# A change to a kernel

A Trainium2 kernel in raw Bass. Each change is traced through the code before it is run; then its result is given, and at the end why.

## The inputs

From the reference program:

~~~python
D_MODEL = 1024
BATCH = 1
SEQ = 512
DEPTH = 1
D_CONV = D_MODEL
CONV_A_WIDTH = 3
EXPAND = 2
D_INNER = EXPAND * D_MODEL
HEAD_DIM = 64
N_HEADS = D_INNER // HEAD_DIM
N_GROUPS = 4
D_STATE = 128
SSD_CONV_WIDTH = 4
CHUNK = 128
D_XBC = D_INNER + 2 * N_GROUPS * D_STATE
D_FF = 2816
FFN_CONV_WIDTH = 3
N_IN = 2 * D_MODEL + 3 * D_CONV + D_INNER + D_XBC + N_HEADS
EPS = 1e-5
DT_MIN = 1e-3
DT_MAX = 1e-1
HGRN_KDIM = 128
HGRN_VDIM = 128
HGRN_HEADS = D_MODEL // HGRN_KDIM
HGRN_WIDTH = HGRN_HEADS * HGRN_KDIM
GLA_CHUNK = 64
SG_CHUNK = 128
SG_GROUP_CH = 128
SG_GROUPS = D_MODEL // SG_GROUP_CH
SG_WIDTH = SG_GROUPS * SG_GROUP_CH
IN_SPLITS = (HGRN_WIDTH, HGRN_WIDTH, HGRN_WIDTH, HGRN_WIDTH, HGRN_WIDTH,
             SG_WIDTH, SG_WIDTH, SG_WIDTH, D_MODEL, D_MODEL)
IN_WIDTH = 5 * HGRN_WIDTH + 3 * SG_WIDTH + 2 * D_MODEL
RMS_EPS = 1e-6
LN_EPS = 1e-5
LB_FLOOR = 1e-20
_drawn_inputs = setup_inputs
def setup_inputs(seed=0):
    out = dict(first_inputs(seed))
    for name, value in second_inputs(seed + 1).items():
        if name != "x":
            out[name + "_2"] = value
    return out
def setup_inputs(seed=0):
    import zlib
    import numpy as np
    out = dict(_drawn_inputs(seed))
    spreads = {}
    factors = {'ssd_conv_b': 3.712,
     'd_skip': 7.921,
     'ssd_norm_w': 5.303,
     'norm_ffn_w': 3.828,
     'ffn_conv_b': 5.904,
     'gnorm_w_2': 4.373,
     'ln_w_2': 6.084,
     'ln_b_2': 30.778,
     'b_s_2': 2.825}
    for name, (base, spread) in spreads.items():
        noise = np.random.default_rng([zlib.crc32(name.encode()), seed]).standard_normal(out[name].shape)
        drawn = base * np.exp(spread * noise) if base else spread * noise
        out[name] = __import__('jax').numpy.asarray(drawn.astype(out[name].dtype))
    for name, factor in factors.items():
        out[name] = (out[name] * factor).astype(out[name].dtype)
    return out
~~~

## The kernel

This version passes the check below. Parts that the changes do not touch are left out, as marked.

~~~python
from contextlib import ExitStack
import numpy as np
import concourse.bass as bass
from concourse import mybir
P = 128
T = 512
D = 1024
KT = D // P
D_INNER = 2 * D
HEADS = 32
HEAD_DIM = 64
GROUPS = 4
D_STATE = 128
D_XBC = D_INNER + 2 * GROUPS * D_STATE
D_FF = 2816
FT = D_FF // P
# ... lines 17 to 21 left out
RAW_RING = 4
HI_RING = 3
AHEAD = 2
ACCS = 3
LEVELS = (64, 32, 16, 8, 4)
# ... lines 27 to 33 left out
GATE_A, GATE_S, B_A, C_A, V_A, Z, XBC = np.cumsum([0, D, D, D, D, D, D_INNER]).tolist()
# ... lines 35 to 75 left out
PROLOGUE = ([("v", j) for j in range(KT)] + [("f", 0), ("b", 0), ("q", 0), ("i", 0), ("u", 0), ("u", 1)])
# ... lines 77 to 87 left out
VISIT = [
# ... lines 89 to 113 left out
NLEV = len(LEVEL_STEP)
# ... lines 115 to 130 left out
def fourth_uses():
    out = []
    for h in range(KT):
        if h:
            out += [("stat", h - 1)]
        out += [("mix", j) for j in MIXES[h][:1]] + [("state", h, 0)]
        out += [("state", h, 1)] + [("mix", j) for j in MIXES[h][1:]]
# ... lines 138 to 143 stand in the diff
        keys += head_blocks(h)
    keys += [("pa", j) for j in range(KT)] + [("out", j) for j in range(KT)]
    return keys
# ... lines 147 to 156 left out
def build(nc, x_in, wall, par_in, consts_in, masks_in, ws_in, bs_in, spill, running, out):
    ctx = ExitStack()
    with ctx:
        base = [-(-nc.sbuf_base // 64) * 64]
        def place(name, shape, dtype, at):
            return nc.alloc_sbuf_tensor_at(name, shape, dtype, offset=at)
        def fixed(name, shape, dtype):
            size = int(np.prod(shape[1:])) * (1 if dtype == U8 else 4)
            at = base[0]
            base[0] += -(-size // 64) * 64
            return place(name, shape, dtype, at)
        def sem(name):
            return ctx.enter_context(nc.semaphore(name))
# ... lines 170 to 174 left out
        X = fixed("X", [P, KT, T], F32)
        act_at = base[0]
        u_high = fixed("u_high", [P, KT, T], F32R)
        u_low = fixed("u_low", [P, KT, T], F32R)
        par = fixed("par", [P, NPAR], F32)
        cst = fixed("cst", [P, 5, P], F32)
        ident, ones, upper = cst[:, 0], cst[:, 1], cst[:, 2]
        identR = fixed("identR", [P, P], F32R)
        masks = fixed("masks", [P, len(LEVELS), T], U8)
        tok_at = base[0]
# ... lines 185 to 189 left out
        eps = fixed("eps", [P, 4], F32)
        w_both = fixed("w_both", [P, KT], F32)
        sums = fixed("sums", [P, T], F32)
        F = base[0]
        K = 1024
        def pcol(name, k=0):
            return par[:, PCOL[name] + k:PCOL[name] + k + 1]
        M = place("M", [P, KT, T], F32, F)
        masks_f = place("masks_f", [P, len(LEVELS), T], F32, F)
# ... lines 199 to 203 left out
        t0 = F + 48 * K
# ... lines 205 to 213 left out
        xdt = place("xdt", [P, NCH, T], F32, t0 + 10 * K)
        xdec = place("xdec", [P, NCH - 1, T], F32, t0 + 18 * K)
        seg = place("seg", [P, 2, T], F32, t0 + 24 * K)
        cexp = place("cexp", [P, 2, T], F32, t0 + 28 * K)
        zs = place("zs", [P, 4, T], F32, t0 + 32 * K)
        gsum = place("gsum", [P, GROUPS, T], F32, t0 + 40 * K)
# ... lines 220 to 225 stand in the diff
        h1_raw = place("h1_raw", [P, T], F32, F + 88 * K)
        h1_conv = place("h1_conv", [P, T], F32, F + 90 * K)
        h3_raw = place("h3_raw", [P, T], F32, F + 92 * K)
        sq = place("sq", [P, 2, T], F32, F + 96 * K)
        sq_b = place("sq_b", [P, 2, T], F32, F + 100 * K)
# ... lines 231 to 237 stand in the diff
            at = zone[0]
            zone[0] += -(-int(np.prod(shape[1:])) * 4 // 32) * 32
            return place(name, shape, dtype, at)
        VG = here("VG", [P, KT, T])
        bh_at = zone[0]
        GB = here("GB", [P, KT, T])
        b_high = place("b_high", [P, KT, T], F32R, bh_at)
        SA = place("SA", [P, KT, T], F32, bh_at)
# ... lines 246 to 251 stand in the diff
        ga_at = zone[0]
        AG = here("AG", [P, 2, 2, 2, T])
        X2 = place("X2", [P, KT, T], F32, ga_at)
        R = here("R", [P, 4, T])
# ... lines 256 to 275 left out
        ps = [ctx.enter_context(nc.psum_tensor(f"bank{k}", [P, T], F32)) for k in range(8)]
        side = ps[ACCS:]
        landed = [sem(f"landed{s}") for s in range(RAW_RING)]
        hi_done, lo_done, block_done = sem("hi_done"), sem("lo_done"), sem("block_done")
        acc_free = [sem(f"acc_free{s}") for s in range(ACCS)]
        s_par, s_cst, s_masks, s_out = sem("s_par"), sem("s_cst"), sem("s_masks"), sem("s_out")
# ... lines 282 to 288 stand in the diff
            sem(f"dt_{k}") for k in "ln acum exp done turned tok".split())
        c_tap, c_silu = sem("conv_tap"), sem("conv_silu")
        s3_done, s3_free, st_done, st_taken, s_scaled = (
            sem(f"ssd_{k}") for k in "third third_free state state_taken scaled".split())
        s_min, s_exp, s_mat, s_y, s_ytaken = (sem(f"ssd_{k}") for k in "min exp mat y ytaken".split())
# ... lines 294 to 300 stand in the diff
        v_sum, v_cent, v_sq, v_added, v_rstd = (sem(f"ln_{k}") for k in "sum cent sq added rstd".split())
        visit = sem("visit")
        mx_scaled, mx_biased, mx_split = sem("mix_scaled"), sem("mix_biased"), sem("mix_split")
        t_done, t_free, f4_done, f4_free = sem("turn_done"), sem("turn_free"), sem("fourth_done"), sem("fourth_free")
        g_soft, g_log, g_low = sem("gate_soft"), sem("gate_log"), sem("gate_low")
        x_diff, x_exp, x_pair, x_mm, x_put = (sem(f"hg_{k}") for k in "diff exp pair mm put".split())
        e_key, e_tot, e_exp, e_mul = (sem(f"edge_{k}") for k in "key tot exp mul".split())
        o_mm, o_sq, o_rstd, o_taken, ya_split, n_split = (
            sem(k) for k in "o_mm o_sq o_rstd o_taken ya_split n_split".split())
# ... lines 310 to 321 left out
        def bank(key):
            return ps[TILE[key] % ACCS]
        def wait_block(eng, key):
            eng.wait_ge(block_done, AT[key] + 1)
        def wait_taken(eng, key):
            eng.wait_ge(acc_free[TILE[key] % ACCS], TILE[key] // ACCS + 1)
        def give(ins, key):
            ins.then_inc(acc_free[TILE[key] % ACCS], 1)
        def third_bank(use):
            return side[3 * (THIRD[use] % 2)]
        def wait_third(eng, use):
            eng.wait_ge(s3_done, THIRD[use] + 1)
            wait_for(eng, s3_free, THIRD[use])
        def wait_for(eng, s, count):
            if count > 0:
# ... lines 337 to 352 stand in the diff
                sp.dma_start(out.rearrange("(k p) t -> p k t", p=P)[:, k:k + 1], X2[:, k:k + 1]).then_inc(s_out, 16)
            sp.wait_ge(s_out, KT * 16)
        @block.tensor
        def _(pe):
            def wblock(key, moving, k0=0, k1=KT, first=0, at=0, start=True, stop=True, ready=None):
                xh, xl = moving
                n = AT[key]
                acc = bank(key)
                if k0 == first:
                    if start:
                        wait_for(pe, acc_free[TILE[key] % ACCS], TILE[key] // ACCS)
                    pe.wait_ge(lo_done, n + 1)
                for k in range(k0, k1):
                    if ready:
                        pe.wait_ge(ready[0], ready[1] + k + 1)
                    for j, (w, x) in enumerate(((w_high[:, n % HI_RING], xh), (w_high[:, n % HI_RING], xl),
                                                (w_low[:, n % RAW_RING], xh))):
                        ins = pe.matmul(acc[:], w[:, k], x[:, at + k],
                                        start=start and k == first and j == 0,
                                        stop=stop and k == KT - 1 and j == 2)
                if k1 == KT:
                    ins.then_inc(block_done, 1)
            def pair_blocks(first, second, moving, ready, base, stop=True, between=None):
                for key in (first, second):
                    wait_for(pe, acc_free[TILE[key] % ACCS], TILE[key] // ACCS)
                    pe.wait_ge(lo_done, AT[key] + 1)
                xh, xl = moving
                for k in range(KT):
                    pe.wait_ge(ready, base + k + 1)
                    for key in (first, second):
                        n = AT[key]
                        for j, (w, x) in enumerate(((w_high[:, n % HI_RING], xh), (w_high[:, n % HI_RING], xl),
                                                    (w_low[:, n % RAW_RING], xh))):
                            ins = pe.matmul(bank(key)[:], w[:, k], x[:, k], start=k == 0 and j == 0,
                                            stop=stop and k == KT - 1 and j == 2)
                        if k == KT - 1:
                            ins.then_inc(block_done, 1)
                    if between and k == KT // 2:
                        between()
            def stat(summed, squared, both=False):
                for part, (total, last) in enumerate(((sums, sq), (sums_b, sq_b))[:2 if both else 1]):
                    if part == 0:
                        pe.wait_ge(n_sum, summed)
                    pe.matmul(side[part][:], ones, total[:], start=True, stop=False)
                for part, (total, last) in enumerate(((sums, sq), (sums_b, sq_b))[:2 if both else 1]):
                    if part == 0:
                        pe.wait_ge(n_sq, squared)
                    pe.matmul(side[part][:], ones, last[:, (KT - 1) % 2], start=False, stop=True).then_inc(n_stat, 1)
            def turn(use, src, chunks):
                wait_for(pe, t_free, TURN[use])
                for n, c in enumerate(chunks):
                    ins = pe.transpose(side[2][:, n * P:(n + 1) * P], src[:, c * P:(c + 1) * P], ident)
                ins.then_inc(t_done, 1)
            def sum_of(use, src):
# ... lines 407 to 427 stand in the diff
            pe.wait_ge(d_done, 1)
            for j in range(3):
                for c in range(NCH):
                    k = j * NCH + c
                    pe.transpose(side[0][:, k * HEADS:(k + 1) * HEADS], dtw[:, j, c * P:(c + 1) * P],
                                 cst[0:HEADS, 0, 0:HEADS])
# ... lines 434 to 441 left out
            def turn_ssd(use, src, silu):
                pe.wait_ge(c_silu, silu + 1)
# ... lines 444 to 463 left out
            def head_y(g, h):
                n, j = 8 * g + h, h // 2
                rows = slice(HEAD_DIM * (h % 2), HEAD_DIM * (h % 2) + HEAD_DIM)
# ... lines 467 to 501 left out
            pair_blocks(("s_out", 0, 0), ("s_out", 1, 0), (y_high, y_low), y_split, 0, stop=False,
                        between=lambda: group_sum(GROUPS - 1))
            for key in S_OUT[2:]:
                half = key[2]
                wblock(key, (y_high, y_low), at=half * KT, start=half == 0, stop=half == 1,
# ... lines 507 to 529 stand in the diff
            def level(h, n):
                at = NLEV * h + n
                pe.wait_ge(x_pair, at + 1)
                wait_for(pe, x_put, at - 1)
# ... lines 534 to 605 left out
            for h in range(KT):
                blocks = head_blocks(h)
                steps = half_steps(h)
                for c, key in enumerate(blocks):
                    moving = (b_high, b_low) if key[0] == "pb" else U
                    if key == ("pb", 0):
                        pe.wait_ge(mx_split, KT)
                    wblock(key, moving)
                    for q in steps[2 * c] + steps[2 * c + 1]:
                        step(h, q)
            for j in range(KT):
# ... lines 617 to 623 stand in the diff
        def _(act):
            link = Chain(act, astep)
            def high(n):
                if n >= NBLK:
                    return
                act.wait_ge(landed[n % RAW_RING], 16 * (n // RAW_RING) + 16)
                wait_for(act, block_done, n - HI_RING + 1)
                act.activation(w_high[:, n % HI_RING], raw[:, n % RAW_RING], ACT.Copy).then_inc(hi_done, 1)
            def ahead(key):
                high(AT[key] + AHEAD)
            def evac(key, out, func=ACT.Copy, rows=P, **kw):
                wait_block(act, key)
                give(act.activation(out, bank(key)[0:rows], func, **kw), key)
            def power(out, src, stat, scale, bias):
# ... lines 638 to 649 stand in the diff
                if second is not None:
# ... lines 651 to 669 stand in the diff
            act.wait_ge(s_par, 16)
            evac(("dt", 0), dtw[:, 3], ACT.Identity, bias=par[0:HEADS, PCOL["dt_bias"]:PCOL["dt_bias"] + 1], rows=HEADS)
# ... lines 672 to 763 left out
            def cast_y(k):
# ... lines 765 to 770 left out
                act.activation(y_high[:, k], Y[:, k], ACT.Copy).then_inc(y_cast, 1)
# ... lines 772 to 774 left out
            for m, key in enumerate(S_OUT):
# ... lines 776 to 782 left out
                if m == 0:
# ... lines 784 to 788 left out
                    evac(("gate_s", KT - 1), sig_s[:, KT - 1], ACT.Sigmoid)
                    table[0] = "sigmoid"
            for j in range(KT):
                ahead(("o", j))
# ... lines 793 to 827 stand in the diff
            act.activation(lbc[:, 1], lbc[:, 1], ACT.Ln).then_inc(lb_a, 1)
            act.activation(lbc[:, 2], lbc[:, 2], ACT.Ln).then_inc(lb_a, 1)
            def gate_abs(h):
# ... lines 831 to 833 left out
                ks = [link.mark(act.activation(g[:, d], R[:, d], ACT.Abs)) for d in range(2)]
# ... lines 835 to 844 left out
            def gate_floor(h):
                g = AG[:, h % 2, :, 1]
                ks = []
# ... lines 848 to 864 left out
            def level_exp(h, n):
                if h >= KT:
                    return
                at = NLEV * h + n
                act.wait_ge(x_diff, at + 1)
                x = XL[:, at % 3]
                act.activation(x[:, 0], x[:, 0], ACT.Exp, scale=1.0 if n == 0 else -1.0)
# ... lines 872 to 879 stand in the diff
                    act.wait_ge(v_cent, k + 1)
                    wait_for(act, v_added, k - 1)
                    act.activation(ln_sq[k % 2], VG[:, k], ACT.Square).then_inc(v_sq, 1)
                if key == ("b", 0):
                    act.wait_ge(t_done, TURN[("mean",)] + 1)
                    act.activation(ln_a[:], side[2][:], ACT.Copy, scale=1.0 / D).then_inc(t_free, 1)
# ... lines 886 to 888 left out
                if key == ("q", 0):
                    ks = gate_abs(0)
# ... lines 891 to 893 left out
                if key == ("i", 0):
                    ks = gate_floor(0)
# ... lines 896 to 908 left out
            def end_of_head(h):
                silu, gelu, sigmoid = VISIT[h]
                direct = head_blocks(h)[7]
                def through(key, func):
                    at = place_of(key)
# ... lines 914 to 1002 left out
            for h in range(KT):
                first = {s[0]: key for key, s in zip(head_blocks(h), block_steps(h))}
# ... lines 1005 to 1020 left out
                        act.activation(SA[:, k], SA[:, k], ACT.Sigmoid).then_inc(visit, 1)
            act.preload_act_table_set(LOG_SET)
# ... lines 1023 to 1031 stand in the diff
            tt, stt, ts, cp = dve.tensor_tensor, dve.scalar_tensor_tensor, dve.tensor_scalar, dve.tensor_copy
            def low(n):
                if n >= NBLK:
                    return
                dve.wait_ge(hi_done, n + 1)
                tt(w_low[:, n % RAW_RING], raw[:, n % RAW_RING], w_high[:, n % HI_RING].bitcast(F32),
                   ALU.subtract).then_inc(lo_done, 1)
            def ahead(key):
                low(AT[key] + AHEAD)
            def split(value, high, lowp, done):
                link(cp(high, value))
                tt(lowp, value, high.bitcast(F32), ALU.subtract).then_inc(done, 1)
            def causal(out, x, taps, bias=None):
# ... lines 1045 to 1048 left out
                for s in range(1, len(taps)):
                    ins = stt(out[:, s:], x[:, :T - s], taps[-1 - s], out[:, s:], ALU.mult, ALU.add)
                    if s < len(taps) - 1:
                        link(ins)
                return ins
            link(dve.memset(eps[:, 0:1], EPS))
# ... lines 1055 to 1097 stand in the diff
                dve.wait_ge(a_split, j + 1)
            ahead(("dt", 0))
            dve.wait_ge(d_ln, 2)
            dt, acum, dec = dtw[:, 0], dtw[:, 1], dtw[:, 2]
            link(stt(dt, dtw[:, 3], 0.0, dtw[:, 4], ALU.max, ALU.add))
# ... lines 1103 to 1107 left out
            tt(dec.rearrange("h (c t) -> h c t", t=P), a4[:, :, P - 1:P].to_broadcast([HEADS, NCH, P]), a4,
               ALU.subtract).then_inc(d_acum, 1)
# ... lines 1110 to 1118 left out
            cp(decay_b[:].rearrange("p c h -> p (c h)"), side[1][:, 0:NCH * HEADS]).then_inc(d_tok, 1)
# ... lines 1120 to 1127 left out
            def conv(g, e):
# ... lines 1129 to 1191 left out
            def beside(g, i, turn):
# ... lines 1193 to 1211 left out
                if turn == 3:
# ... lines 1213 to 1216 left out
                    rows = {27: (0, 1), 28: (2, 3)} if g < 2 else {22: (0,), 23: (1,), 25: (2,), 26: (3,)}
# ... lines 1218 to 1234 left out
            for m, key in enumerate(S_OUT):
# ... lines 1236 to 1253 left out
                for j in (0, 1) if key[1] == 1 else (key[1],):
                    done = ("s_out", j, 1)
                    wait_block(dve, done)
                    give(tt(sums[:], sig_s[:, j], bank(done)[:], ALU.mult), done)
                    wait_taken(dve, done)
# ... lines 1259 to 1304 stand in the diff
            tt(lbc[:, 1], lbr, lbr, ALU.subtract).then_inc(lb_v, 1)
            dve.wait_ge(lb_a, 1)
            link(dve.reciprocal(lbc[:, 2], lbc[:, 1]))
            link(tt(lbc[:, 1], lbc[:, 1], lbc[:, 2], ALU.mult))
            link(tt(lbc[:, 0], lbc[:, 1], lbc[:, 1], ALU.subtract))
            link(ts(lbc[:, 5], lbc[:, 0], -1.0, 1.0, ALU.mult, ALU.add))
            link(cp(lbc[:, 1], lbc[:, 5]))
            ts(lbc[:, 2], lbc[:, 0], LB_FLOOR, 2.0 ** 40, ALU.max, ALU.mult).then_inc(lb_v, 1)
# ... lines 1313 to 1318 left out
            def gate_log(h):
                g, a = AG[:, h % 2, :, 1], AG[:, h % 2, :, 0]
                ks = []
# ... lines 1322 to 1343 left out
            def diff(h, n):
                if h >= KT:
                    return
                at = NLEV * h + n
                x = XL[:, at % 3]
                wait_for(dve, x_mm, at - 2)
                if 0 < n < NLEV - 1:
                    w = LEVELS[n - 1]
                    for d in range(2):
                        ag = AG[:, h % 2, d]
                        first, step = (0, T + w) if d == 0 else (w, T - w)
# ... lines 1355 to 1365 left out
            def pair(h, n):
                if h >= KT:
                    return
                at = NLEV * h + n
                dve.wait_ge(x_exp, at + 1)
# ... lines 1371 to 1374 left out
            def put(h, n):
                at = NLEV * h + n
                dve.wait_ge(x_mm, at + 1)
                if n == 0:
                    wait_for(dve, o_mm, h)
                wait_for(dve, x_put, at)
                scores, attc = (t.rearrange("p (c t) -> p c t", c=NCH) for t in (side[at % 2][:], att[:]))
                if n == 0:
                    tt(attc, scores, cst[:, 3:4].to_broadcast([P, NCH, P]), ALU.mult).then_inc(x_put, 1)
                elif n < NLEV - 1:
                    dve.copy_predicated(att[:], masks[:, n - 1], side[at % 2][:]).then_inc(x_put, 1)
                else:
                    ahead_of = XL[:, at % 3, 0]
                    link(tt(ahead_of.rearrange("p (c t) -> p c t", c=NCH), scores,
                            cst[:, 4:5].to_broadcast([P, NCH, P]), ALU.mult))
# ... lines 1390 to 1399 stand in the diff
                    if k == KT - 1:
                        dve.sem_inc(v_sum, 1)
                def add_square(k):
                    dve.wait_ge(v_sq, k + 1)
                    if k == 1:
                        tt(mixed[:], ln_sq[0], ln_sq[1], ALU.add).then_inc(v_added, 2)
                    elif k:
                        dve.wait_ge(v_added, k)
                        tt(mixed[:], mixed[:], ln_sq[k % 2], ALU.add).then_inc(v_added, 1)
# ... lines 1409 to 1411 left out
                if key == ("b", 0):
                    dve.wait_ge(t_free, TURN[("mean",)] + 1)
                    for k in range(KT):
                        tt(VG[:, k], VG[:, k], ln_a[:], ALU.subtract).then_inc(v_cent, 1)
# ... lines 1416 to 1440 left out
            def states(h, d):
# ... lines 1442 to 1444 left out
                for k, n in enumerate(order):
                    st = side[4][:, n * P:(n + 1) * P]
# ... lines 1447 to 1513 left out
            for h in range(KT):
                first = {s[0]: key for key, s in zip(head_blocks(h), block_steps(h))}
# ... lines 1516 to 1524 left out
            for j in range(KT):
# ... lines 1526 to 1532 left out
                link(tt(n_tmp[:], n_tmp[:], VG[:, j], ALU.add))
                split(n_tmp[:], u_high[:, j], u_low[:, j], n_split)
                dve.wait_ge(n_split, j + 1)
            for j in range(KT):
# ... lines 1537 to 1543 stand in the diff
        @block.gpsimd
        def _(pool):
# ... lines 1546 to 1548 left out
            for n in range(HEADS):
                if n >= 4:
                    pool.wait_ge(s_exp, 2 * (n - 4) + 1)
                    pool.wait_ge(s_min, n - 4 + 1)
                row = running[n:n + 1, :]
# ... lines 1554 to 1559 stand in the diff
            for k in range(0, KT, 2):
                pool.dma_start(scratch[:, k:k + 2], X[:, k:k + 2]).then_inc(s_spill, 16)
            pool.wait_ge(s_spill, 16 * KT // 2)
            pool.wait_ge(o_sq, KT)
            for k in range(0, KT, 2):
                pool.dma_start(X2[:, k:k + 2], scratch[:, k:k + 2]).then_inc(s_back, 16)
# ... lines 1566 to 1578 left out
def weight_block(w, key):
    name, j = key[:2]
    w_in, w2 = w["w_in"][0], w["w_in_2"][0]
    def cut(m, at, k0=0):
        return m[k0 * P:(k0 + KT) * P, at:at + P].reshape(KT, P, P).transpose(1, 0, 2)
    first = dict(conv_c=C_A, conv_v=V_A, conv_b=B_A, gate_a=GATE_A, gate_s=GATE_S, ssd_b=XBC + D_INNER,
# ... lines 1585 to 1633 left out
    spill = nc.dram_tensor("residual", (D, T), F32, kind="Internal").ap()
# ... lines 1635 to 1639 left out
~~~

## The check

Each version is built for the chip and then run in the instruction-level simulator with its race detector on. The run must end, and the outputs must be finite and agree with the reference within bounds. A version can fail by a data race, a semaphore race, a deadlock, NaN or inf, wrong values, a read of memory that it has not written, or a refusal by the build. The simulator fills memory that was never written with NaN and refuses most reads of bytes that still belong to an earlier tile.

## Change 1, to the kernel above

~~~diff
--- before.py
+++ after.py
@@ -138,6 +138,9 @@
     out += [("stat", KT - 1)]
     return {k: n for n, k in enumerate(out)}
 TURN, FOURTH = turns(), fourth_uses()
+EARLY, MIXED, FFN_ROWS, SECOND_EARLY, SECOND = range(5)
+LATE = 2
+V_EARLY = 4
 def stream():
     keys = first_stream() + PROLOGUE
     for h in range(KT):
@@ -220,6 +223,8 @@
         rows_of = [place(f"rows{k}", [P, T], F32, at) for k, at in enumerate((acum_at, acum_at + 2 * K, F + 112 * K, F + 114 * K))]
         Btok = place("Btok", [P, NCH, P], F32, t0 + 48 * K)
         sig_s = place("sig_s", [P, KT, T], F32, t0 + 48 * K)
+        early_high = place("early_high", [P, KT, T], F32R, t0 + 16 * K)
+        early_low = place("early_low", [P, KT, T], F32R, t0 + 32 * K)
         y_low = place("y_low", [P, 2 * KT, T], F32R, act_at)
         f_high = place("f_high", [P, FT, T], F32R, F)
         f_low = place("f_low", [P, FT, T], F32R, F + 44 * K)
@@ -231,7 +236,7 @@
         scaled = place("scaled", [P, 2, T], F32, F + 104 * K)
         rs = place("rs", [P, T], F32, F + 108 * K)
         sums_b = place("sums_b", [P, T], F32, F + 110 * K)
-        rs_b = place("rs_b", [P, T], F32, F + 112 * K)
+        rs_b = place("rs_b", [P, T], F32, tok_at)
         n_tmp = place("n_tmp", [P, T], F32, tok_at)
         zone = [F]
         def here(name, shape, dtype=F32):
@@ -246,6 +251,8 @@
         bl_at = zone[0]
         UG = here("UG", [P, KT, T])
         b_low = place("b_low", [P, KT, T], F32R, bl_at)
+        n_high_rows = place("n_high_rows", [P, KT, T], F32R, bh_at)
+        n_low_rows = place("n_low_rows", [P, KT, T], F32R, bl_at)
         ya_high = place("ya_high", [P, KT, T], F32R, bl_at)
         Ya = place("Ya", [P, KT, T], F32, x_at)
         ya_low = place("ya_low", [P, KT, T], F32R, x_at)
@@ -282,7 +289,8 @@
         s_x = [sem(f"s_x{k}") for k in range(KT // 2)]
         vstep, astep = sem("vstep"), sem("astep")
         s_init, s_fin = sem("s_init"), sem("s_fin")
-        n_sq, n_odd, n_sum, n_stat, n_root, n_prod = (sem(f"norm_{k}") for k in "sq odd sum stat root prod".split())
+        n_sq, n_sum, n_stat, n_root, n_prod = (sem(f"norm_{k}") for k in "sq sum stat root prod".split())
+        v_gelu, s_moved = sem("v_gelu"), sem("s_moved")
         n_scaled, n_high, s_split = sem("norm_scaled"), sem("norm_high"), sem("s_split")
         a_used, a_split = sem("a_used"), sem("a_split")
         d_ln, d_acum, d_exp, d_done, d_turned, d_tok = (
@@ -294,7 +302,7 @@
         s_rows, s_row = sem("ssd_rows"), [sem(f"ssd_row{k}") for k in range(4)]
         z_done, y_gated, g_sq, g_sum, g_root = (sem(k) for k in "z_done y_gated g_sq g_sum g_root".split())
         y_normed, y_cast, y_split, m_split = (sem(k) for k in "y_normed y_cast y_split m_split".split())
-        f_conv, f_silu, f_used, f_split = (sem(f"mlp_{k}") for k in "conv silu used split".split())
+        f_conv, f_silu, f_split = (sem(f"mlp_{k}") for k in "conv silu split".split())
         x_added, x_scaled = sem("x_added"), sem("x_scaled")
         s_ws, s_spill, s_back = sem("s_ws"), sem("s_spill"), sem("s_back")
         lb_a, lb_v = sem("lb_a"), sem("lb_v")
@@ -337,16 +345,19 @@
                 eng.wait_ge(s, count)
         @block.sync
         def _(sp):
-            for k in range(0, KT, 2):
+            def load_x(k):
                 sp.dma_start(X[:, k:k + 2], x_in.rearrange("(k p) t -> p k t", p=P)[:, k:k + 2]).then_inc(s_x[k // 2], 16)
-                if k == 0:
-                    sp.dma_start(cst[:], consts_in).then_inc(s_cst, 16)
+            load_x(0)
             sp.dma_start(par[:], par_in).then_inc(s_par, 16)
             for n in range(NBLK):
                 if n >= RAW_RING:
                     sp.wait_ge(block_done, n - RAW_RING + 1)
                 sp.dma_start(raw[:, n % RAW_RING], wall[n].rearrange("p (k c) -> p k c", k=KT)).then_inc(landed[n % RAW_RING], 16)
-                if n == RAW_RING - 1:
+                if n == 1:
+                    for k in range(2, KT, 2):
+                        load_x(k)
+                    sp.dma_start(cst[:], consts_in).then_inc(s_cst, 16)
+                if n == 2 * RAW_RING:
                     sp.dma_start(masks_f[:], masks_in).then_inc(s_masks, 16)
             for k in range(KT):
                 sp.wait_ge(s_fin, k + 1)
@@ -407,21 +418,17 @@
                 wait_for(pe, t_free, TURN[use])
                 pe.matmul(side[2][:], ones, src, start=True, stop=True).then_inc(t_done, 1)
             U = (u_high, u_low)
-            pe.wait_ge(s_cst, 16)
-            for k in range(KT):
-                if k % 2 == 0:
-                    pe.wait_ge(n_sq, k // 2 + 1)
-                else:
-                    pe.wait_ge(n_odd, k // 2 + 1)
-                pe.matmul(side[0][:], ones, (sq if k % 2 == 0 else sq_b)[:, k // 2 % 2],
-                          start=k == 0, stop=k == KT - 1).then_inc(n_stat, 1)
-            for j in range(KT):
-                if j == 0:
-                    pair_blocks(("conv_c", j), ("conv_v", j), U, s_split, 0)
-                else:
-                    wblock(("conv_c", j), U)
-                    wblock(("conv_v", j), U)
-                wblock(("conv_b", j), U)
+            def first_norm():
+                pe.wait_ge(s_cst, 16)
+                stat(KT - 1, KT)
+            EARLY_ROWS = (early_high, early_low)
+            pair_blocks(("conv_c", 0), ("conv_v", 0), EARLY_ROWS, s_split, KT * EARLY)
+            first_norm()
+            wblock(("conv_b", 0), EARLY_ROWS)
+            for j in range(1, KT):
+                for name in ("conv_c", "conv_v", "conv_b"):
+                    wblock((name, j), EARLY_ROWS if j < LATE else U,
+                           ready=(s_split, KT * MIXED) if (name, j) == ("conv_c", LATE) else None)
             wblock(("dt", 0), U)
             for j in range(KT):
                 wblock(("gate_a", j), U)
@@ -507,23 +514,24 @@
                        ready=(y_split, KT) if key[1] == 0 else None)
             for j in range(KT):
                 wblock(("o", j), (m_high, m_low), ready=None if j else (m_split, 0))
-            stat(KT - 1, KT // 2 + KT)
-            for j in range(FT):
-                if j == 0:
-                    pair_blocks(("up1", j), ("up3", j), U, s_split, KT)
-                else:
-                    wblock(("up1", j), U)
-                    wblock(("up3", j), U)
+            pair_blocks(("up1", 0), ("up3", 0), U, s_split, KT * FFN_ROWS, between=lambda: stat(2 * (KT - 1), 2 * KT))
+            for j in range(1, FT):
+                wblock(("up1", j), U)
+                wblock(("up3", j), U)
             for j in range(KT):
                 for part in range(3):
                     k0 = 0 if part < 2 else 3 * KT - FT
                     at = part * KT if part < 2 else FT - KT
                     wblock(("down", j, part), (f_high, f_low), k0=k0, first=k0, at=at, start=part == 0, stop=part == 2,
                            ready=None if j else (f_split, at))
-            stat(2 * (KT - 1), KT // 2 + 2 * KT, both=True)
-            pair_blocks(("v", 0), ("v", 1), U, s_split, 2 * KT)
+            pair_blocks(("v", 0), ("v", 1), U, s_split, KT * SECOND_EARLY,
+                        between=lambda: stat(3 * (KT - 1), 3 * KT, both=True))
+            N = (n_high_rows, n_low_rows)
             for key in PROLOGUE[2:]:
-                wblock(key, U)
+                if key == ("u", 0):
+                    pe.wait_ge(s_moved, 16 * 4)
+                moving = U if key[0] == "u" or key in PROLOGUE[:V_EARLY] else N
+                wblock(key, moving, ready=(s_split, KT * SECOND) if key == ("v", V_EARLY) else None)
                 if key == ("f", 0):
                     pe.wait_ge(v_sum, 1)
                     sum_of(("mean",), mixed[:])
@@ -617,7 +625,7 @@
                 wblock(("pa", j), (ya_high, ya_low), ready=None if j else (ya_split, 0))
             for j in range(KT):
                 wblock(("out", j), U, ready=None if j else (n_split, 0))
-            stat(3 * (KT - 1), KT // 2 + 3 * KT)
+            stat(4 * (KT - 1), 4 * KT)
         def lbcol(k, d, h):
             return lbc[:, k, d * KT + h:d * KT + h + 1]
         @block.scalar
@@ -638,12 +646,12 @@
                 act.wait_ge(n_stat, stat)
                 link(act.activation(out[:], src, ACT.Ln, scale=scale, bias=bias))
                 act.activation(out[:], out[:], ACT.Exp, scale=-0.5).then_inc(n_root, 1)
-            def highs(n):
-                for k in range(KT):
-                    act.wait_ge(n_scaled, n * KT + k + 1)
-                    act.activation(u_high[:, k], scaled[:, k % 2], ACT.Copy).then_inc(n_high, 1)
+            def cast(n, k, out):
+                act.wait_ge(n_scaled, n * KT + k + 1)
+                act.activation(out[:, k], scaled[:, k % 2], ACT.Copy).then_inc(n_high, 1)
             def square(n, j, x, second=None):
-                act.wait_ge(x_added, n * KT + j + 1)
+                if n:
+                    act.wait_ge(x_added, (n - 1) * KT + j + 1)
                 if j > 1:
                     act.wait_ge(n_sum, n * (KT - 1) + j - 1)
                 ins = act.activation(sq[:, j % 2], x, ACT.Square)
@@ -651,19 +659,27 @@
                     ins = act.activation(sq_b[:, j % 2], x, ACT.Square, scale=second)
                 ins.then_inc(n_sq, 1)
             act.preload_act_table_set(LOG_SET)
-            for k in range(0, KT, 2):
-                act.wait_ge(s_x[k // 2], 16)
-                if k >= 4:
-                    act.wait_ge(n_stat, k - 3)
-                act.activation(sq[:, k // 2 % 2], X[:, k], ACT.Square).then_inc(n_sq, 1)
-            high(0)
+            for k in range(KT):
+                cast(EARLY, k, early_high)
+                square(0, k, X[:, k])
+                if k < 2:
+                    high(k)
+            high(2)
             act.wait_ge(s_init, 1)
-            power(rs, side[0][:], KT, 1.0 / D, eps[:, 0:1])
-            high(1)
-            highs(0)
+            power(rs, side[0][:], 1, 1.0 / D, eps[:, 0:1])
+            for k in range(2):
+                cast(MIXED, k, u_high)
+            at = 2
             for j in range(KT):
                 for c, name in enumerate(("conv_c", "conv_v", "conv_b")):
-                    ahead((name, j))
+                    if (name, j) != ("conv_c", 0):
+                        ahead((name, j))
+                    if j < LATE:
+                        if name != "conv_c":
+                            for k in range(at, min(at + 2, KT)):
+                                cast(MIXED, k, u_high)
+                            at += 2
+                        continue
                     wait_for(act, a_used, j - 1)
                     evac((name, j), stage[:, j % 2, c])
             ahead(("dt", 0))
@@ -793,35 +809,42 @@
                 if j == 0:
                     act.preload_act_table_set(LOG_SET)
                 else:
-                    square(0, j - 1, X[:, j - 1])
-            square(0, KT - 1, X[:, KT - 1])
-            power(rs, side[0][:], KT + 1, 1.0 / D, eps[:, 0:1])
-            highs(1)
+                    cast(FFN_ROWS, j - 1, u_high)
+                    square(1, j - 1, X[:, j - 1])
+            cast(FFN_ROWS, KT - 1, u_high)
+            square(1, KT - 1, X[:, KT - 1])
             for j in range(FT):
                 ahead(("up1", j))
-                wait_for(act, f_used, 2 * j - 1)
-                evac(("up1", j), h1_raw[:])
+                if j == 0:
+                    power(rs, side[0][:], 2, 1.0 / D, eps[:, 0:1])
                 ahead(("up3", j))
                 act.wait_ge(f_conv, j + 1)
                 act.activation(h1_conv[:], h1_conv[:], ACT.Silu).then_inc(f_silu, 1)
-                wait_for(act, f_used, 2 * j)
-                evac(("up3", j), h3_raw[:])
             for j in range(KT):
                 for part in range(3):
                     ahead(("down", j, part))
                 if j == 0:
                     act.preload_act_table_set(LOG_SET)
                 else:
-                    square(1, j - 1, X[:, j - 1], pcol("final_norm_w", j - 1))
-            square(1, KT - 1, X[:, KT - 1], pcol("final_norm_w", KT - 1))
-            act.wait_ge(n_stat, KT + 3)
+                    cast(SECOND_EARLY, j - 1, u_high)
+                    square(2, j - 1, X[:, j - 1], pcol("final_norm_w", j - 1))
+            cast(SECOND_EARLY, KT - 1, u_high)
+            square(2, KT - 1, X[:, KT - 1], pcol("final_norm_w", KT - 1))
+            ahead(("v", 0))
+            act.wait_ge(n_stat, 4)
             link(act.activation(rs[:], side[0][:], ACT.Ln, scale=1.0 / D, bias=eps[:, 0:1]))
             act.activation(rs_b[:], rs[:], ACT.Exp, scale=-1.0).then_inc(n_root, 1)
             link(act.activation(rs[:], rs[:], ACT.Exp, scale=-0.5))
             act.wait_ge(n_prod, 1)
             link(act.activation(rs_b[:], rs_b[:], ACT.Ln, scale=1.0 / D, bias=eps[:, 1:2]))
             act.activation(rs_b[:], rs_b[:], ACT.Exp, scale=-0.5).then_inc(n_root, 1)
-            highs(2)
+            ahead(("v", 1))
+            for k in range(4):
+                cast(SECOND, k, n_high_rows)
+            ahead(("v", 2))
+            for k in range(4, KT):
+                cast(SECOND, k, n_high_rows)
+            ahead(("v", 3))
             act.wait_ge(lb_v, 1)
             act.activation(lbc[:, 1], lbc[:, 1], ACT.Exp).then_inc(lb_a, 1)
             act.wait_ge(lb_v, 2)
@@ -872,8 +895,13 @@
                 act.activation(x[:, 1], x[:, 1], ACT.Exp, scale=-1.0 if n == 0 else 1.0).then_inc(x_exp, 1)
             ks = None
             for c, key in enumerate(PROLOGUE):
-                ahead(key)
-                if c:
+                if c >= V_EARLY:
+                    ahead(key)
+                if c == V_EARLY:
+                    for k in range(V_EARLY):
+                        wait_taken(act, ("v", k))
+                        act.activation(VG[:, k], VG[:, k], ACT.Gelu_apprx_tanh).then_inc(v_gelu, 1)
+                elif c > V_EARLY:
                     before = PROLOGUE[c - 1]
                     evac(before, place_of(before), ACT.Gelu_apprx_tanh if before[0] == "v" else ACT.Copy)
                 def ln_square(k):
@@ -1023,9 +1051,9 @@
             for j in range(KT):
                 ahead(("out", j))
                 if j:
-                    square(2, j - 1, X2[:, j - 1])
-            square(2, KT - 1, X2[:, KT - 1])
-            power(rs, side[0][:], KT + 4, 1.0 / D, eps[:, 1:2])
+                    square(3, j - 1, X2[:, j - 1])
+            square(3, KT - 1, X2[:, KT - 1])
+            power(rs, side[0][:], 5, 1.0 / D, eps[:, 1:2])
         @block.vector
         def _(dve):
             link = Chain(dve, vstep)
@@ -1055,43 +1083,81 @@
             link(dve.memset(eps[:, 1:2], RMS_EPS))
             link(dve.memset(eps[:, 3:4], -0.5 * float(np.log(P))))
             dve.memset(eps[:, 2:3], LN_EPS).then_inc(s_init, 1)
-            for k in range(1, KT, 2):
-                dve.wait_ge(s_x[k // 2], 16)
-                if k >= 5:
-                    dve.wait_ge(n_stat, k - 3)
-                tt(sq_b[:, k // 2 % 2], X[:, k], X[:, k], ALU.mult).then_inc(n_odd, 1)
-            low(0)
-            def normed(n, root, weight, x, r, between=None):
-                def finish(k):
-                    dve.wait_ge(n_high, n * KT + k + 1)
-                    tt(u_low[:, k], scaled[:, k % 2], u_high[:, k].bitcast(F32), ALU.subtract).then_inc(s_split, 1)
-                dve.wait_ge(n_root, root)
-                for k in range(KT):
-                    if k > 1:
-                        dve.wait_ge(s_split, n * KT + k - 1)
-                    stt(scaled[:, k % 2], x[:, k], weight(k), r[:], ALU.mult, ALU.mult).then_inc(n_scaled, 1)
-                    if k:
-                        finish(k - 1)
-                    elif between:
-                        between()
-                finish(KT - 1)
+            def finish(n, k, high, lowp):
+                dve.wait_ge(n_high, n * KT + k + 1)
+                tt(lowp[:, k], scaled[:, k % 2], high[:, k].bitcast(F32), ALU.subtract).then_inc(s_split, 1)
+            def early(n, k, weight, high, lowp):
+                wait_for(dve, s_split, n * KT + k - 1)
+                ts(scaled[:, k % 2], X[:, k], weight, None, ALU.mult).then_inc(n_scaled, 1)
+            def rooted(n, k, weight, r, high, lowp):
+                wait_for(dve, s_split, n * KT + k - 1)
+                stt(scaled[:, k % 2], X[:, k], weight, r[:], ALU.mult, ALU.mult).then_inc(n_scaled, 1)
+            def add_squares(n, k, both=False):
+                dve.wait_ge(n_sq, n * KT + k + 1)
+                for total, s in ((sums, sq), (sums_b, sq_b))[:2 if both else 1]:
+                    ins = tt(total[:], s[:, 0] if k == 1 else total[:], s[:, k % 2], ALU.add)
+                    if not both or total is sums_b:
+                        ins.then_inc(n_sum, 2 if k == 1 else 1)
+                        dve.wait_ge(n_sum, n * (KT - 1) + k + 1)
             dve.wait_ge(s_par, 16)
-            normed(0, 1, lambda k: pcol("norm_mix_w", k), X, rs, lambda: low(1))
+            first = (early_high, early_low)
+            for k in range(KT):
+                if k % 2 == 0:
+                    dve.wait_ge(s_x[k // 2], 16)
+                early(EARLY, k, pcol("norm_mix_w", k), *first)
+                if k:
+                    finish(EARLY, k - 1, *first)
+                if 2 <= k:
+                    add_squares(0, k - 1) if k < KT else None
+                if k < 2:
+                    low(k)
+            finish(EARLY, KT - 1, *first)
+            low(2)
+            U = (u_high, u_low)
+            def mixed_row(k):
+                rooted(MIXED, k, pcol("norm_mix_w", k), rs, *U)
+                if k:
+                    finish(MIXED, k - 1, *U)
+                if k == KT - 1:
+                    finish(MIXED, k, *U)
+            def under_root(key, out):
+                wait_block(dve, key)
+                give(tt(out, bank(key)[:], rs[:], ALU.mult), key)
+                wait_taken(dve, key)
+            dve.wait_ge(n_root, 1)
+            for k in range(2):
+                mixed_row(k)
             link(tt(w_both[:], par[:, PCOL["final_norm_w"]:PCOL["final_norm_w"] + KT],
                     par[:, PCOL["norm_w_2"]:PCOL["norm_w_2"] + KT], ALU.mult))
-            dve.wait_ge(s_cst, 16)
-            link(cp(identR[:], ident))
-            dve.wait_ge(s_masks, 16)
-            link(cp(masks[:], masks_f[:]))
+            at = 2
             for j in range(KT):
                 st = stage[:, j % 2]
-                ahead(("conv_c", j))
+                if j:
+                    ahead(("conv_c", j))
                 ahead(("conv_v", j))
-                wait_taken(dve, ("conv_v", j))
+                if j < LATE:
+                    under_root(("conv_c", j), st[:, 0])
+                    under_root(("conv_v", j), st[:, 1])
+                else:
+                    wait_taken(dve, ("conv_v", j))
                 link(tt(conv_p[:], st[:, 0], st[:, 1], ALU.mult))
                 link(causal(conv_o[:], conv_p[:], [pcol("conv_a_w", k * KT + j) for k in range(3)]))
+                if j < LATE:
+                    for k in range(at, min(at + 2, KT)):
+                        mixed_row(k)
+                    at += 2
                 ahead(("conv_b", j))
-                wait_taken(dve, ("conv_b", j))
+                if j < LATE:
+                    under_root(("conv_b", j), st[:, 2])
+                    for k in range(at, min(at + 2, KT)):
+                        mixed_row(k)
+                    at += 2
+                else:
+                    wait_taken(dve, ("conv_b", j))
+                if j == LATE:
+                    link(cp(identR[:], ident))
+                    dve.wait_ge(s_masks, 16)
+                    link(cp(masks[:], masks_f[:]))
                 tt(conv_o[:], conv_o[:], st[:, 2], ALU.mult).then_inc(a_used, 1)
                 dve.wait_ge(a_used, j + 1)
                 split(conv_o[:], a_high[:, j], a_low[:, j], a_split)
@@ -1259,46 +1325,63 @@
                     link(tt(M[:, j], M[:, j], sums[:], ALU.add))
                     split(M[:, j], m_high[:, j], m_low[:, j], m_split)
                     dve.wait_ge(m_split, j + 1)
-            def residual(n, j, key, x, both=False):
+            def residual(n, j, key, x, both=False, rows=None, weight=None):
+                if j and rows is not None:
+                    finish(rows, j - 1, *U)
                 if j >= 2:
-                    k = j - 1
-                    dve.wait_ge(n_sq, KT // 2 + n * KT + k + 1)
-                    for total, s in ((sums, sq), (sums_b, sq_b))[:2 if both else 1]:
-                        ins = tt(total[:], s[:, 0] if k == 1 else total[:], s[:, k % 2], ALU.add)
-                        if not both or total is sums_b:
-                            ins.then_inc(n_sum, 2 if k == 1 else 1)
-                            dve.wait_ge(n_sum, n * (KT - 1) + k + 1)
+                    add_squares(n, j - 1, both)
                 wait_block(dve, key)
                 give(tt(x[:, j], x[:, j], bank(key)[:], ALU.add), key)
                 wait_taken(dve, key)
                 dve.sem_inc(x_added, 1)
+                if rows is not None:
+                    early(rows, j, weight, *U)
+                    if j == KT - 1:
+                        finish(rows, j, *U)
             for j in range(KT):
                 ahead(("o", j))
-                residual(0, j, ("o", j), X)
-            normed(1, 2, lambda k: pcol("norm_ffn_w", k), X, rs)
+                residual(1, j, ("o", j), X, rows=FFN_ROWS, weight=pcol("norm_ffn_w", j))
             for j in range(FT):
                 ahead(("up1", j))
-                wait_taken(dve, ("up1", j))
+                if j == 0:
+                    dve.wait_ge(n_root, 2)
+                under_root(("up1", j), h1_raw[:])
                 taps = [pcol("ffn_conv_w", k * FT + j) for k in range(3)]
                 link(causal(h1_conv[:], h1_raw[:], taps, pcol("ffn_conv_b", j)))
                 dve.sem_inc(f_conv, 1)
-                dve.sem_inc(f_used, 1)
                 ahead(("up3", j))
-                wait_taken(dve, ("up3", j))
+                under_root(("up3", j), h3_raw[:])
                 dve.wait_ge(f_silu, j + 1)
-                tt(h1_conv[:], h1_conv[:], h3_raw[:], ALU.mult).then_inc(f_used, 1)
-                dve.wait_ge(f_used, 2 * j + 2)
+                link(tt(h1_conv[:], h1_conv[:], h3_raw[:], ALU.mult))
                 split(h1_conv[:], f_high[:, j], f_low[:, j], f_split)
                 dve.wait_ge(f_split, j + 1)
             for j in range(KT):
                 for part in range(3):
                     ahead(("down", j, part))
-                residual(1, j, ("down", j, 2), X, both=True)
+                residual(2, j, ("down", j, 2), X, both=True, rows=SECOND_EARLY, weight=w_both[:, j:j + 1])
+            ahead(("v", 0))
             dve.wait_ge(n_root, 3)
             tt(rs_b[:], rs_b[:], side[1][:], ALU.mult).then_inc(n_prod, 1)
             dve.wait_ge(n_root, 4)
             link(tt(rs_b[:], rs_b[:], rs[:], ALU.mult))
-            normed(2, 4, lambda k: w_both[:, k:k + 1], X, rs_b)
+            ahead(("v", 1))
+            def v_under_roots(k):
+                wait_block(dve, ("v", k))
+                give(tt(VG[:, k], bank(("v", k))[:], rs_b[:], ALU.mult), ("v", k))
+            N = (n_high_rows, n_low_rows)
+            for k in range(2):
+                v_under_roots(k)
+            for k in range(KT):
+                rooted(SECOND, k, w_both[:, k:k + 1], rs_b, *N)
+                if k:
+                    finish(SECOND, k - 1, *N)
+                if k == 3:
+                    ahead(("v", 2))
+                if k == 5:
+                    v_under_roots(2)
+            finish(SECOND, KT - 1, *N)
+            ahead(("v", 3))
+            v_under_roots(3)
             for k in range(KT):
                 stt(X[:, k], X[:, k], pcol("final_norm_w", k), rs[:], ALU.mult, ALU.mult).then_inc(x_scaled, 1)
             lbr = par[:, PCOL["lower_bounds_2"]:PCOL["lower_bounds_2"] + 2 * KT]
@@ -1390,10 +1473,14 @@
                     tt(att[:], att[:], ahead_of, ALU.add).then_inc(x_put, 1)
             link(dve.memset(ext[1][:, 0:1], 0.0))
             for c, key in enumerate(PROLOGUE):
-                ahead(key)
-                if c and PROLOGUE[c - 1][0] == "v":
-                    k = c - 1
-                    wait_taken(dve, ("v", k))
+                if c >= V_EARLY:
+                    ahead(key)
+                ks = range(V_EARLY) if c == V_EARLY else [c - 1] if c > V_EARLY and PROLOGUE[c - 1][0] == "v" else []
+                for k in ks:
+                    if k < V_EARLY:
+                        dve.wait_ge(v_gelu, k + 1)
+                    else:
+                        wait_taken(dve, ("v", k))
                     if k:
                         ins = tt(mixed[:], VG[:, 0] if k == 1 else mixed[:], VG[:, k], ALU.add)
                         link(ins)
@@ -1537,7 +1624,7 @@
                 ahead(("out", j))
                 if j == 0:
                     dve.wait_ge(s_back, 16 * KT // 2)
-                residual(2, j, ("out", j), X2)
+                residual(3, j, ("out", j), X2)
             dve.wait_ge(n_root, 5)
             for k in range(KT):
                 stt(X2[:, k], X2[:, k], pcol("final_norm_w_2", k), rs[:], ALU.mult, ALU.mult).then_inc(s_fin, 1)
@@ -1554,6 +1641,11 @@
                 pool.dma_start(rows_of[n % 4][:], bass.AP(row.tensor, row.offset, [[0, P], [1, T]])).then_inc(s_row[n % 4], 16)
             wait_block(pool, ("v", 0))
             pool.dma_start(ws_t[:], ws_in).then_inc(s_ws, 16)
+            wait_block(pool, ("v", V_EARLY - 1))
+            pool.wait_ge(s_split, KT * SECOND + KT)
+            for k in range(0, KT, 4):
+                pool.dma_start(u_high[:, k:k + 4], n_high_rows[:, k:k + 4]).then_inc(s_moved, 16)
+                pool.dma_start(u_low[:, k:k + 4], n_low_rows[:, k:k + 4]).then_inc(s_moved, 16)
             pool.wait_ge(x_scaled, KT)
             pool.dma_start(bs_row[:], bs_in).then_inc(s_ws, 16)
             scratch = spill.rearrange("(k p) t -> p k t", p=P)
~~~

### Trace

1. The diff, in order.
- Constants EARLY..SECOND = 0..4, LATE = 2, V_EARLY = 4.
- `early_high`/`early_low` at t0+16K and t0+32K; `rs_b` moves to `tok_at`; `n_high_rows`/`n_low_rows` at `bh_at`/`bl_at`.
- Semaphores: `n_odd` and `f_used` go, `v_gelu` and `s_moved` come.
- SP: X, cst and masks loads reordered, masks at n = 8.
- PE: early rows for conv j < 2, `stat` inside pairs, N rows for v4..i0.
- ACT: `cast`, new `square` numbering, fewer evacuations.
- DVE: `early`, `rooted`, `finish`, `add_squares`, `under_root`, the new conv loop, `residual`, `v_under_roots`.
- Prologue: batched gelu. Pool: four moves to U.

2. First norm, squares and scaled. Can `sq` be overwritten early? ACT row k does `cast`, then `square(0,k)`, which for k > 1 waits `n_sum` ≥ k-1. DVE adds row 1 in trip k=2 (increment 2), row 2 in k=3 (3), row 6 in k=7 (7). Row 2's square waits 1 and needs add 1, which needs only `n_sq` ≥ 2. Row 7 waits 6, which is add 5, the last reader of `sq[1]`. `stat(7, 8)` matches both totals. `scaled[k%2]` waits `s_split` ≥ k-1, the finish of row k-2. No overwrite and no cycle. `square(0,k)` has no X wait of its own, but `cast` before it waits `n_scaled`, and DVE waited `s_x` first.

3. Startup weights. DVE `low(0)` and `low(1)` sit in trips 0 and 1, and ACT `high(0)`, `high(1)` follow rows 0 and 1. `high(2)`/`low(2)` come after row 7. PE's pair waits `lo_done` 1 and 2, then `s_split` 1..8. `first_norm` waits `s_cst`; SP issues cst after raw 1 with no block wait. This closes.

4. MIXED rows against `ahead`. ACT: power, casts 0 and 1, high(3) (block_done ≥ 1), casts 2,3, high(4) (≥ 2), casts 4,5, high(5) (≥ 3), high(6) (≥ 4), casts 6,7, high(7) (≥ 5), high(8) (≥ 6). DVE: rows 0,1, low(3), `under_root` c0 and v0, rows 2,3, low(4), b0, rows 4,5, low(5), low(6), c1 and v1, rows 6,7, low(7), b1. Does low(6) before c1's evacuation block? It needs block 3, which needs acc_free[0] ≥ 1, given at c0, and lo_done 4. It runs. The middle trip meets in the same order; row 7 finishes inside its own call and brings `s_split` to 16. PE reads U first at conv_c 2 with base 8·1. The DVE outputs for j < 2 multiply by `rs` per column, which commutes with the matmul.

5. Stage ring. ACT first writes stage at j=2 after `a_used` ≥ 1, so the slot 0 reads are over. j=3 waits 2. acc_free changes hands from DVE to ACT behind PE's own wait on the earlier count, so increments stay ordered.

6. Removed `dve.wait_ge(s_cst, 16)`: is `cp(identR[:], ident)` unordered? PE waited `s_cst` before `n_stat` 1, ACT waited that before `n_root` 1, and DVE waited that. It is ordered. Masks: the DMA follows raw 8, whose wait is block_done ≥ 5; DVE waits `s_masks` at j=2 after conv_b 2 (block 8) is taken. No cycle. `masks_f` shares F with M; the placements of `stage`, `conv_p` and `a_high` are left out, so their overlap cannot be settled. `early_high` starts where a 16 KiB set of conv temporaries from t0 would end, and `early_low` ends at F+96K, just below `sq`.

7. o loop. `cast(FFN_ROWS)` writes `u_high` while `y_low` aliases it. `early` comes after `wait_block(("o", 0))`, and blocks finish in order, so all s_out reads are over. `sq` and `scaled` alias `sig_s` (F+96K..112K); DVE's last sig_s reads precede the first o residual. ACT at o j waits high(AT+2), block_done ≥ AT, hence block j-1 only; DVE `finish(j-1)` in residual j then gets its cast. Row 7's finish waits `n_high` 24, given by the cast after ACT's loop. `n_sum` reaches 14 and `n_sq` 16, as `stat(14, 16)` asks; `s_split` ends at 24.

8. FFN. With `f_used` gone, can `h1_raw` be overwritten while read? Only DVE writes and reads it, and the causal steps and last op are linked. `h1_conv` goes DVE, `f_conv`, ACT silu, `f_silu`, DVE, then `f_split` ≥ j+1 before reuse. `h3_raw`'s reader is linked. `rs` is guarded by `n_root` 2, and up1 is scaled before the biased convolution, so the bias is not scaled. Values hold.

9. down loop. U's last reader is up3 21, before the down blocks; rows are written after block (down,0,2). `n_sum` reaches 21, `n_sq` 24, `s_split` 32. `stat(..., both=True)` adds two, n_stat 4, as ACT waits. The final stat uses 28 and 32 with n_stat 5. `x_added` grows 8 per residual and `square` now waits (n-1)·8+j+1: consistent.

10. Second branch. `v_under_roots(0)` writes VG over `f_high` after block v0, so the down reads are over; N at F+16K..F+48K follows block v1. DVE: low(v3), v0, v1, rows 0..3, low(v4), rows 4,5, v2, rows 6,7, low(v5), v3. ACT: high(v3), casts 0..3, high(v4), casts 4..7, high(v5). high(v5) needs block v2, whose lo_done came at `ahead(("v", 0))`. PE v3 needs v0 given; v4 needs v1. No circle.

11. Move to U. Pool waits block v3 (last reader of unrooted U) and `s_split` ≥ 40, exactly 8·5. Two trips of two DMAs give 64, equal to `16 * 4`, waited by PE before u0. The full count means the data has landed, as the Trainium skill's DMA page states. UG aliases `n_low_rows`, yet u0 is evacuated only after its block, behind that wait. The placements of f, b, q, i are left out.

12. Batched gelu. ACT at c=4 does high(v6), needing block v3, waits taken for v0..v3, and increments `v_gelu` to 4; DVE waits k+1. At c=5 it evacuates v4. `v_sum` rises at c=8 with k=7. Each VG row is summed once.

13. `rs_b` at `tok_at`: it is written by ACT after n_stat 4, long past the token work, and `n_tmp` comes after the heads. Which fixed tensors start there is left out. `ws_t` now may load sooner, at block v0; `rs_b` has left F+112K, and `stat` ran before v0 ended. Semaphore total: two out, two in. The F32R writes and SBUF-to-SBUF copies keep the dtype.

14. No fault follows from the printed lines. The riskiest new access is the DMA write of `u_high` under PE's v3 reads, closed by `wait_block(pool, ("v", V_EARLY - 1))`. Remaining risk lies in unseen placements. The forecast is a pass.

Verdict before the run: it passes the check (chance of passing: 77 in 100).

### Result

The version passed the check. It also gave the right result on a Trainium2 chip.

## Why change 1 passed

A near version deadlocked:

~~~text
DeadlockException: Deadlock detected!
simulate(): machine quiescent with 55 timeline(s) still parked — deadlock:
  core 0 I-10760: parked on SemWait { wait: SyncWait { sync_type: semaphore, id: 175, ant_name: Some("lb_v"), wait_mode: sem_ge_imm, wait_value: Some(1), wait_reg: None }, receive_overhead_ns: 8 }
  core 0 I-14187: parked on SemWait { wait: SyncWait { sync_type: semaphore, id: 104, ant_name: Some("hi_done"), wait_mode: sem_ge_imm, wait_value: Some(187), wait_reg: None }, receive_overhead_ns: 7 }
[cut]
~~~

From that version to this one:

~~~diff
--- before.py
+++ after.py
@@ -845,4 +845,5 @@
             for k in range(4, KT):
                 cast(SECOND, k, n_high_rows)
+            ahead(("v", 3))
             act.wait_ge(lb_v, 1)
             act.activation(lbc[:, 1], lbc[:, 1], ACT.Exp).then_inc(lb_a, 1)
@@ -895,5 +896,5 @@
             ks = None
             for c, key in enumerate(PROLOGUE):
-                if c > 2:
+                if c >= V_EARLY:
                     ahead(key)
                 if c == V_EARLY:
~~~

Most fragile is the hand-over between ACT and DVE at the end of the second norm. DVE's `ahead(("v", 3))` calls `low` for block v5, which waits `hi_done`. Only afterwards does DVE run `v_under_roots(3)`, the `X` scaling and the first `lb_v` increment. ACT must therefore issue the cast of v5 before `act.wait_ge(lb_v, 1)`. It does: `ahead(("v", 3))` stands just above that wait. That cast needs only block v2 done, whose weights and bank do not depend on `lb_v`. The prologue then starts its own `ahead` at `if c >= V_EARLY:`, so each block is cast once.

In the near version ACT reached `ahead(("v", 3))` only in the prologue, under `if c > 2:`, behind the `lb_v` wait. DVE waited for the cast, ACT for DVE. The message shows both ends: `lb_v` at 1 and `hi_done` at 187. The 187 is the `n + 1` of `low(186)`, likely block v5; the message names no engine and the full stream count is not printed. The deciding rule comes from the code: each queue stops at its own wait, so an increment placed behind it cannot release the other queue. The chip run of this version was right; the near version on a chip is not run.

The trace in hindsight. The forecast was right. Step 10 decided it: it puts ACT's high(v5) after casts 4..7 and DVE's low(v5) before v3, and ties high(v5) to block v2. It does not name the `lb_v` wait that follows, which is what made that position vital. Steps 4 to 7 and 9 recount correctly: `n_sum` 14 and 21, `s_split` 16, 24 and 32. Step 6 rested on unprinted placements and guessed the 16 KiB set of conv temporaries; steps 11 and 13 also met left-out placements, and step 13 guessed at `ws_t`. The pass shows no harmful overlap there in the simulator, and the chip run gave right values.

To carry over. When weight casts and their residuals are moved between loops on two engines, check that each cast is issued before any wait whose increment the other engine gives only after using that cast.
